# A change to a kernel

A Trainium2 kernel in Tile. Each change is traced through the code before it is run; then its result is given, and at the end why.

## The inputs

From the reference program:

~~~python
D_MODEL = 1024
BATCH = 1
SEQ = 128
DEPTH = 1
DEC_BATCH = 1
DEC_SEQ = 1024
PAST_LEN = 128
GRID_W = 64
MIX_WIDTH = D_MODEL
POOL_WIDTH = MIX_WIDTH // 2
LRU_WIDTH = MIX_WIDTH - POOL_WIDTH
IN_WIDTH = POOL_WIDTH + 2 * LRU_WIDTH
POOL_WINDOWS = (2, 4, 8, 16)
POOL_GROUPS = len(POOL_WINDOWS)
POOL_GROUP_DIM = POOL_WIDTH // POOL_GROUPS
LRU_HEADS = 8
LRU_HEAD_DIM = LRU_WIDTH // LRU_HEADS
CONV_WIDTH = 4
CONV_LEFT = 2
LRU_C = 8.0
N_DIRS = 2
D_FF = ((8 * D_MODEL + 3 * 256 - 1) // (3 * 256)) * 256
N_MOD = 6
NORM_EPS = 1e-6
kernel_name = 'hymba_pool_rglru_prefix_dit_step'
_drawn_inputs = setup_inputs
def setup_inputs(seed: int = 0) -> dict:
    key = jax.random.key(seed)
    ks = jax.random.split(key, 24)
    f32 = jnp.float32
    nrm = lambda k, shape, s: jax.random.normal(k, shape, f32) * s
    a0 = jax.random.uniform(ks[20], (DEPTH, N_DIRS, LRU_WIDTH), f32, minval=0.9, maxval=0.999)
    s0 = a0 ** (1.0 / LRU_C)
    lam = jnp.log(s0) - jnp.log1p(-s0)
    return {
        'x_prompt': nrm(ks[0], (BATCH, SEQ, D_MODEL), 1.0),
        'x_sample': nrm(ks[1], (DEC_BATCH, DEC_SEQ, D_MODEL), 1.0),
        'c': nrm(ks[2], (DEC_BATCH, D_MODEL), 1.0),
        'state_lru': nrm(ks[3], (DEC_BATCH, DEPTH, N_DIRS, LRU_WIDTH), 0.5),
        'c_ctx': nrm(ks[4], (D_MODEL,), 1.0),
        'w_mod': nrm(ks[5], (DEPTH, D_MODEL, N_MOD * D_MODEL), D_MODEL ** -0.5),
        'b_mod': nrm(ks[6], (DEPTH, N_MOD * D_MODEL), 0.01),
        'norm_mix_pre': 1.0 + nrm(ks[7], (DEPTH, D_MODEL), 0.05),
        'norm_mix_post': 1.0 + nrm(ks[8], (DEPTH, D_MODEL), 0.05),
        'norm_ffn_pre': 1.0 + nrm(ks[9], (DEPTH, D_MODEL), 0.05),
        'norm_ffn_post': 1.0 + nrm(ks[10], (DEPTH, D_MODEL), 0.05),
        'w_in': nrm(ks[11], (DEPTH, D_MODEL, IN_WIDTH), D_MODEL ** -0.5),
        'w_pool': nrm(ks[12], (DEPTH, POOL_GROUPS, POOL_GROUP_DIM, POOL_GROUP_DIM), POOL_GROUP_DIM ** -0.5),
        'pool_scale': 1.0 + nrm(ks[13], (DEPTH, POOL_WIDTH), 0.1),
        'conv_w': nrm(ks[14], (DEPTH, CONV_WIDTH, LRU_WIDTH), CONV_WIDTH ** -0.5),
        'conv_b': nrm(ks[15], (DEPTH, LRU_WIDTH), 0.01),
        'lru_w_a': nrm(ks[16], (DEPTH, N_DIRS, LRU_HEADS, LRU_HEAD_DIM, LRU_HEAD_DIM), LRU_HEAD_DIM ** -0.5),
        'lru_b_a': nrm(ks[17], (DEPTH, N_DIRS, LRU_WIDTH), 0.01),
        'lru_w_x': nrm(ks[18], (DEPTH, N_DIRS, LRU_HEADS, LRU_HEAD_DIM, LRU_HEAD_DIM), LRU_HEAD_DIM ** -0.5),
        'lru_b_x': nrm(ks[19], (DEPTH, N_DIRS, LRU_WIDTH), 0.01),
        'lru_lambda': lam,
        'w_out': nrm(ks[21], (DEPTH, MIX_WIDTH, D_MODEL), MIX_WIDTH ** -0.5),
        'w_ffn_in': nrm(ks[22], (DEPTH, D_MODEL, 2 * D_FF), D_MODEL ** -0.5),
        'w_ffn_out': nrm(ks[23], (DEPTH, D_FF, D_MODEL), D_FF ** -0.5),
    }
def setup_inputs(seed=0):
    import zlib
    import numpy as np
    out = dict(_drawn_inputs(seed))
    spreads = {}
    factors = {'state_lru': 3.714,
     'b_mod': 3.214,
     'pool_scale': 2.99,
     'conv_b': 3.501,
     'lru_b_a': 45.719,
     'lru_b_x': 8.0}
    for name, (base, spread) in spreads.items():
        noise = np.random.default_rng([zlib.crc32(name.encode()), seed]).standard_normal(out[name].shape)
        drawn = base * np.exp(spread * noise) if base else spread * noise
        out[name] = __import__('jax').numpy.asarray(drawn.astype(out[name].dtype))
    for name, factor in factors.items():
        out[name] = (out[name] * factor).astype(out[name].dtype)
    return out
~~~

## The kernel

This version passes the check below. Parts that the changes do not touch are left out, as marked.

~~~python
from contextlib import ExitStack
import concourse.bass as bass
import concourse.tile as tile
from concourse import mybir
from concourse._compat import with_exitstack
F32 = mybir.dt.float32
F32R = mybir.dt.float32r
I32 = mybir.dt.int32
AF = mybir.ActivationFunctionType
OP = mybir.AluOpType
D = 1024
KT = 8
SEQ = 128
T = 1152
NT = 9
TG = 384
NG = 3
FF = 22
LT = 4
GRID = 64
WINDOWS = (2, 4, 8, 16)
EPS = 1e-6
NSLOT = 19
PITCH = 80
PADW = 152 + 16 * PITCH
VEC = {}
_o = 0
for _n, _w in (("bm1", 16), ("bm2", 16), ("g1", 8), ("g2", 8), ("cw", 16), ("cb", 4), ("ps", 4),
               ("lam", 8), ("ba", 8), ("bx", 8), ("st", 8), ("edge", 64)):
    VEC[_n] = (_o, _w)
    _o += _w
NVEC = _o
SEM = 0.15
DMA_RATE = 360e3
# ... lines 35 to 40 stand in the diff
        self.tile = None
        self.users = 0
        self.seq = None
    @property
# ... lines 45 to 48 left out
    def all(self):
        return [(self, i) for i in range(self.n)]
# ... lines 51 to 54 left out
class Sched:
    def __init__(self, counts):
        self.ops = []
        self.counts = counts
# ... lines 59 to 63 left out
    def op(self, engs, fn, r=(), w=(), tset=None, prio=None, lat=0.0):
        o = Op()
        o.idx = len(self.ops)
        o.engs = engs
        o.tag = self.tag
        o.fn = fn
        o.tset = tset
        o.prio = o.idx + self.shift if prio is None else prio
        o.lat = lat
        deps = set()
        bufs = []
        for k in r:
            if k in self.lastw:
                deps.add(self.lastw[k])
        for k in w:
            if k in self.lastw:
                deps.add(self.lastw[k])
            deps.update(self.lastr.get(k, ()))
        for k in r:
            self.lastr.setdefault(k, []).append(o)
        for k in w:
            self.lastw[k] = o
            self.lastr[k] = []
        for k in list(r) + list(w):
            if isinstance(k[0], Buf) and k[0] not in bufs:
                bufs.append(k[0])
                k[0].users += 1
        o.deps = deps - {o}
        o.bufs = bufs
        o.start = o.end = None
        self.ops.append(o)
        return o
    def run(self):
        order = {}
# ... lines 98 to 102 left out
        nxt = {t: 0 for t in order}
        free = {t: [0.0] * self.counts[t] for t in order}
        left = {}
        bend = {}
        engs = {}
# ... lines 108 to 115 left out
        for o in self.ops:
            nd[o] = len(o.deps)
            for d in o.deps:
                succ.setdefault(d, []).append(o)
# ... lines 120 to 122 left out
        for b in {b for o in self.ops for b in o.bufs}:
            left[b] = b.users
        alive = set()
        cur_set = None
        dma_free = 0.0
        out = []
        n = len(self.ops)
# ... lines 130 to 136 stand in the diff
                    for d in o.deps:
                        x = d.end + lat_of(d.eng, e)
                        if x > t:
                            t = x
                    ok = True
# ... lines 142 to 175 stand in the diff
                cur_set = o.tset[0]
            o.eng = e
            o.start = t
            if e == "SP":
                s = max(t + 0.6, dma_free)
                dma_free = s + dur
                engs[e] = t + 0.1
                o.end = dma_free + DMA_LAT - 0.6
            else:
                o.end = t + dur
                engs[e] = o.end
            o.end += o.lat
# ... lines 188 to 194 stand in the diff
                left[b] -= 1
                if not left[b]:
                    free[b.tag].append(bend[b] + SEM)
                    free[b.tag].sort()
            for e2, _ in o.engs:
                cand[e2].remove(o)
            for s in succ.get(o, ()):
                nd[s] -= 1
                if not nd[s]:
                    enq(s)
            out.append(o)
        return out
def lat_of(a, b):
# ... lines 208 to 216 stand in the diff
    return (("ACT", cp(n, ps) + 0.093 * ptr),)
def c_dve(n, fast=False, ptr=0):
    return (("DVE", 0.068 + n * (0.52 if fast else 1.042) / 1000 + 0.067 * ptr),)
def c_any(n, ps=False):
    return c_act(n, ps) + c_dve(n, not ps)
SIG, EXP, SQ, GEL, SIL, TANH = ("sig",), ("exp",), ("sqrt",), ("gelu",), ("silu",), ("sig", "exp", "gelu", "silu")
@with_exitstack
def kernel_body(ctx: ExitStack, tc: tile.TileContext, x, cT, vec, rows, w_modA, w_modB, w_in, w_gate,
                      w_pool, w_out, w_fi, w_fo, y, st_out):
    nc = tc.nc
    const = ctx.enter_context(tc.tile_pool(name="const", bufs=1))
    sp = ctx.enter_context(tc.tile_pool(name="slots", bufs=1))
# ... lines 229 to 240 stand in the diff
        def fn(e):
            k = {a: (b() if callable(b) else b) for a, b in kw.items()}
            nc.scalar.activation(dst(), src(), func, **k)
        return S.op(c_act(n, ps, ptr), fn, r, w, tset)
    def anycopy(dst, src, w, r, n, ps=False, engs=None):
        def fn(e):
            if e == "ACT":
                nc.scalar.activation(dst(), src(), AF.Copy)
            else:
                nc.vector.tensor_copy(dst(), src())
        return S.op(engs or c_any(n, ps), fn, r, w)
# ... lines 252 to 259 left out
    def dve(fn, w, r, n, fast=False, ptr=0):
        return S.op(c_dve(n, fast, ptr), lambda e: fn(), r, w)
    def tt(dst, a, b, w, r, n, op=OP.mult):
        return dve(lambda: nc.vector.tensor_tensor(dst(), a(), b(), op=op), w, r, n)
# ... lines 264 to 267 left out
    def pool(fn, w, r, dur):
        return S.op((("POOL", dur),), lambda e: fn(), r, w)
# ... lines 270 to 272 left out
    class Unit:
        def __init__(self, src, tag="ring"):
            raw = sb("raw", "raw", (128, 1024))
            dma(lambda: raw.t, lambda: src, raw.all(), [], 524288)
            self.h = h = sb("uh", tag, (128, 1024), F32R)
            self.l = l = sb("ul", tag, (128, 1024), F32R)
            split(lambda: raw.t, lambda: h.t, lambda: l.t, h.all(), l.all(), raw.all(), 1024)
    def rsqrt_mean(ss):
        r = tiny("r")
        a = sb("a", "tiny", (128, 2), n=2)
        act(lambda: a.t[:, 0:1], lambda: ss.t[:, 0:1], [a[0]], ss.all(), AF.Sqrt, 1, tset=SQ, scale=1.0 / D,
            bias=epsc)
        dve(lambda: nc.vector.tensor_scalar(a.t[:, 1:2], ss.t[:, 0:1], -0.5 / D, -0.5 * EPS, op0=OP.mult, op1=OP.add),
            [a[1]], ss.all(), 1)
        def fn():
            nc.vector.reciprocal(r.t[:, 0:1], a.t[:, 0:1])
            nc.vector.scalar_tensor_tensor(r.t[:, 1:2], r.t[:, 0:1], a.t[:, 1:2], r.t[:, 0:1],
                                           op0=OP.mult, op1=OP.mult)
            nc.vector.scalar_tensor_tensor(r.t[:, 0:1], r.t[:, 1:2], 1.5, r.t[:, 0:1], op0=OP.add, op1=OP.mult)
        S.op((("DVE", 0.6),), lambda e: fn(), a.all(), r.all())
# ... lines 293 to 298 stand in the diff
    LO = const.tile([128, KT, T], F32R, name="LO")
    sT = const.tile([128, KT, 2, 16], F32, name="sT")
    s1 = const.tile([128, KT, 2], F32, name="s1")
    b1 = const.tile([128, KT, 2], F32, name="b1")
    s2 = const.tile([128, KT, 2], F32, name="s2")
    b2 = const.tile([128, KT, 2], F32, name="b2")
    sm = const.tile([128, 8, 6], F32, name="sm")
    stT = const.tile([128, 2, LT], F32, name="stT")
    gdram = dram.tile([2, 2, D], F32, name="gdram")
    x1d = dram.tile([T, D], F32, name="x1d")
# ... lines 309 to 312 left out
    def V(name):
        o, w = VEC[name]
        return vt[:, o:o + w]
    VK = [("vt",)]
    dma(lambda: cv, lambda: cT, [("cv",)], [], 8192)
# ... lines 318 to 323 stand in the diff
        tset=SIL)
    xs = {}
    def load_x(t):
        xt = sb("xt", shape=(128, D))
        dma(lambda: xt.t, lambda: x[t * 128:(t + 1) * 128], xt.all(), [], 524288)
        return xt
    def load_modA(q):
        ts = []
        for i in range(4):
            w = sb("wm", "f", (128, 2, 2, 256))
            dma(lambda w=w, i=i: w.t, lambda i=i: w_modA[q, :, 2 * i:2 * i + 2], w.all(), [], 524288)
# ... lines 335 to 341 stand in the diff
        r = rsqrt_mean(ss)
        dve(lambda: nc.vector.tensor_scalar(xn.t, xt.t, r.t[:, 0:1], None, op0=OP.mult), xn.all(),
            xt.all() + r.all(), 1024, True, 1)
        for g in range(2):
            pt = bank("pt")
            def tr(g=g, pt=pt):
                for i in range(4):
                    k = 4 * g + i
                    nc.tensor.transpose(pt.t[:, i * 128:(i + 1) * 128], xn.t[:, k * 128:(k + 1) * 128], ident)
            pe(tr, pt.all(), xn.all() + [("id",)], 0.43)
# ... lines 352 to 357 stand in the diff
                for i in range(4):
                    d, p = stage[4 * g + i].t[:, t * 128:(t + 1) * 128], pt.t[:, i * 128:(i + 1) * 128]
                    if e == "ACT":
                        nc.scalar.activation(d, p, AF.Copy)
                    else:
                        nc.vector.tensor_copy(d, p)
# ... lines 364 to 369 stand in the diff
                for kt in (2 * i, 2 * i + 1):
                    for j in range(4):
                        kind, kk = divmod(j, 2)
                        nc.tensor.matmul(pm.t[32 * j:32 * j + 32, 0:128], sT[:, kt].rearrange("p a b -> p (a b)"),
                                         ws[i].t[:, kt % 2, kind, kk * 128:(kk + 1) * 128],
                                         start=kt == 0, stop=kt == KT - 1)
            pe(fn, pm.all(), ws[i].all() + [("sT",)], 0.33)
        mr = sb("mr", "mr", (128, 256))
        anycopy(lambda: mr.t[:, 0:128], lambda: pm.t[:, 0:128], mr.all(), pm.all(), 128, True)
        pt = bank("pt")
        pe(lambda: nc.tensor.transpose(pt.t[:, 0:128], mr.t[:, 0:128], ident), pt.all(), mr.all() + [("id",)], 0.2)
        o, _ = VEC["bm1"]
        ks = slice(2 * q, 2 * q + 2)
        def fin():
            pv = pt.t[:, 0:128].rearrange("p (a b v r) -> p a b v r", a=2, b=2, v=2)[:, :, :, :, 0]
            bm = vt[:, o:o + 16].rearrange("p (a k) -> p a k", a=2)[:, :, ks]
            nc.vector.tensor_tensor(s1[:, ks], pv[:, 1], bm[:, 1, :, None].to_broadcast([128, 2, 2]), op=OP.add)
            g = V("g1")[:, ks]
            nc.vector.scalar_tensor_tensor(s1[:, ks], s1[:, ks], 1.0, g[:, :, None].to_broadcast([128, 2, 2]),
                                           op0=OP.add, op1=OP.mult)
# ... lines 390 to 395 stand in the diff
            dve(lambda a=a, b=b, v=v: nc.vector.tensor_scalar(
                stage[k].t[:, a:b], stage[k].t[:, a:b], s1[:, k, v:v + 1], b1[:, k, v:v + 1],
                op0=OP.mult, op1=OP.add), sk, [("mod1", k // 2)], b - a, True, 2)
        c = slice(tg * TG, (tg + 1) * TG)
        split(lambda: stage[k].t[:, c], lambda: HT[:, k, c], lambda: LO[:, k, c], K("H", [k], TT(tg)),
              K("L", [k], TT(tg)), sk, TG)
# ... lines 402 to 407 stand in the diff
                wh = u.h.t[:, k * 128:(k + 1) * 128]
                wl = u.l.t[:, k * 128:(k + 1) * 128]
                for i, (w, src) in enumerate(((wh, HT), (wh, LO), (wl, HT))):
                    for tg in tgs:
                        mm(ps[tg].t[:, :TG], w, src[:, k, tg * TG:(tg + 1) * TG],
                           k == 0 and i == 0, k == KT - 1 and i == 2)
            pe(fn, [b for tg in tgs for b in ps[tg].all()], u.h.all() + u.l.all() + K("H", [k], ts) + K("L", [k], ts),
               0.48 * len(tgs))
    us = {}
    def evac_x(j, tg, p):
# ... lines 418 to 428 left out
        else:
            anycopy(lambda: u.t[:, 5 + tg * TG:5 + (tg + 1) * TG], lambda: p.t[:, :TG], [u[tg]], p.all(), TG, True)
    mix = {}
    def evac(m, tg, p):
        if m < 4:
            evac_x(m, tg, p)
        else:
# ... lines 436 to 443 stand in the diff
    wu = {m: None for m in range(12)}
    wu[0] = Unit(w_in[0])
    for t in range(3):
        stage_x(t)
# ... lines 448 to 454 stand in the diff
            for m in M0[1:]:
                wu[m] = Unit(w_in[m])
            for t in range(3, 6):
                xs[t] = load_x(t)
        if q < 3:
            wmq.append(load_modA(q + 1))
# ... lines 461 to 463 left out
        for tg in range(2):
# ... lines 465 to 471 left out
        for tg in range(2):
# ... lines 473 to 478 left out
        pend[m][2] = bank()
        gemm_in(wu[m], pend[m], range(KT), (2,))
        evac(m, 2, pend[m][2])
    ls, e_, z_, zz, q_, ncl = (sm[:, :, i] for i in range(6))
    cl = ls
# ... lines 484 to 491 left out
    def lsig2():
        nc.gpsimd.tensor_tensor(z_, z_, e_, op=OP.mult)
        nc.gpsimd.tensor_tensor(zz, z_, z_, op=OP.mult)
        nc.gpsimd.tensor_scalar(q_, zz, 1.0 / 17, 1.0 / 15, op0=OP.mult, op1=OP.add)
        for n in (13, 11, 9, 7, 5, 3, 1):
            nc.gpsimd.tensor_tensor(q_, q_, zz, op=OP.mult)
            nc.gpsimd.tensor_scalar(q_, q_, 1.0 / n, None, op0=OP.add)
        nc.gpsimd.tensor_tensor(q_, q_, z_, op=OP.mult)
        nc.gpsimd.tensor_scalar(q_, q_, 2.0, None, op0=OP.mult)
        nc.gpsimd.tensor_tensor(ls, ls, q_, op=OP.subtract)
    pool(lsig2, [("ls",)], [("e",), ("z",), ("zz",)], 5.0)
    def lsig3():
        nc.vector.tensor_scalar(ncl, ls, -8.0, 0.0, op0=OP.mult, op1=OP.max)
        nc.vector.tensor_scalar(cl, ncl, -1.0, None, op0=OP.mult)
# ... lines 506 to 511 stand in the diff
        for (a, b), o in zip(SEG, (0, 3)):
            act(lambda a=a, b=b, o=o: xb.t[:, a:b], lambda a=a, b=b, o=o: u.t[:, o + a + 2:o + b + 2], xb.all(),
                u.all() + VK, AF.Identity, b - a, ptr=2, bias=V("cb")[:, j:j + 1], scale=cw[:, 2:3])
            for k in (0, 1, 3):
                dve(lambda a=a, b=b, o=o, k=k: nc.vector.scalar_tensor_tensor(
                    xb.t[:, a:b], u.t[:, o + a + k:o + b + k], cw[:, k:k + 1], xb.t[:, a:b],
                    op0=OP.mult, op1=OP.add), xb.all(), u.all(), b - a, ptr=1)
        xh = sb("xh", dt=F32R)
        xl = sb("xl", dt=F32R)
        split(lambda: xb.t, lambda: xh.t, lambda: xl.t, xh.all(), xl.all(), xb.all(), T)
        raw = sb("graw", "raw", (128, 1024))
        dma(lambda: raw.t[:, :512], lambda: w_gate[j], raw.all(), [], 262144)
# ... lines 524 to 530 stand in the diff
                wc = slice((2 * d + ax) * 128, (2 * d + ax + 1) * 128)
                o = sb("ri", n=3)
                (it if ax else rt)[d] = o
                bias = V("bx" if ax else "ba")[:, d * 4 + j:d * 4 + j + 1]
                for tg in range(NG):
                    c = slice(tg * TG, (tg + 1) * TG)
                    p = bank("pt")
                    def g(c=c, p=p, wc=wc):
                        mm(p.t[:, :TG], gh.t[:, wc], xh.t[:, c], True, False)
                        mm(p.t[:, :TG], gh.t[:, wc], xl.t[:, c], False, False)
                        mm(p.t[:, :TG], gl.t[:, wc], xh.t[:, c], False, True)
# ... lines 542 to 589 stand in the diff
        raw = sb("praw", "raw", (128, 1024))
        dma(lambda: raw.t[:, :512], lambda: w_pool, raw.all(), [], 262144)
        ph = sb("ph", "gw", (128, 512), F32R)
        pl = sb("pl", "gw", (128, 512), F32R)
        split(lambda: raw.t[:, :512], lambda: ph.t, lambda: pl.t, ph.all(), pl.all(), raw.all(), 512)
        pw["h"], pw["l"] = ph, pl
# ... lines 596 to 601 stand in the diff
            nc.gpsimd.memset(X.t[:, 0:8], 0.0)
            nc.gpsimd.memset(X.t[:, 136:152], 0.0)
            nc.gpsimd.memset(X.t[:, 152:].rearrange("p (r c) -> p r c", c=PITCH)[:, :, GRID:], 0.0)
        pool(z, [X[3]], [], 0.4)
        def ev(m, tg, p):
            if tg == 0:
                copy2(((lambda: X.t[:, 8:136], lambda: p.t[:, 0:128]),
                       (lambda: rows_of(X.t, 0, 4), lambda: p.t[:, 128:384].rearrange("p (r c) -> p r c", c=GRID))),
                      [X[0]], p.all())
            else:
# ... lines 612 to 626 stand in the diff
        mix[g] = mx
        def edges():
            el, er = vt[:, e0:e0 + hw], vt[:, e0 + 8:e0 + 8 + hw - 1]
            nc.vector.tensor_tensor(W.t[:, 8:8 + hw], W.t[:, 8:8 + hw], el, op=OP.mult)
            wl = rows_of(W.t, 0, 16)
            nc.vector.tensor_tensor(wl[:, :, 0:hw], wl[:, :, 0:hw], el[:, None, :].to_broadcast([128, 16, hw]),
                                    op=OP.mult)
            if hw > 1:
                nc.vector.tensor_tensor(W.t[:, 137 - hw:136], W.t[:, 137 - hw:136], er, op=OP.mult)
                nc.vector.tensor_tensor(wl[:, :, GRID + 1 - hw:], wl[:, :, GRID + 1 - hw:],
                                        er[:, None, :].to_broadcast([128, 16, hw - 1]), op=OP.mult)
# ... lines 638 to 647 left out
        split(lambda: mx.t, lambda: mh.t, lambda: ml.t, mh.all(), ml.all(), mx.all(), T)
        wc = slice(g * 128, (g + 1) * 128)
        for tg in range(NG):
            c = slice(tg * TG, (tg + 1) * TG)
            p = bank("pt")
            def f(c=c, p=p):
                mm(p.t[:, :TG], pw["h"].t[:, wc], mh.t[:, c], True, False)
                mm(p.t[:, :TG], pw["h"].t[:, wc], ml.t[:, c], False, False)
                mm(p.t[:, :TG], pw["l"].t[:, wc], mh.t[:, c], False, True)
            pe(f, p.all(), pw["h"].all() + pw["l"].all() + mh.all() + ml.all(), 0.48)
# ... lines 658 to 667 stand in the diff
                def fn(raw=raw, kt=kt):
                    for j in range(4):
                        nc.tensor.matmul(pm.t[32 * j:32 * j + 32, 0:256], sT[:, kt].rearrange("p a b -> p (a b)"),
                                         raw.t[:, j * 256:(j + 1) * 256], start=kt == 0, stop=kt == KT - 1)
                pe(fn, pm.all(), raw.all() + [("sT",)], 0.25)
            mr = sb("mr2", "mr", (128, 256))
            anycopy(lambda: mr.t, lambda: pm.t[:, 0:256], mr.all(), pm.all(), 256, True)
            pt = bank("pt")
            def tr():
                for b in range(2):
                    nc.tensor.transpose(pt.t[:, b * 128:(b + 1) * 128], mr.t[:, b * 128:(b + 1) * 128], ident)
# ... lines 679 to 697 left out
            S.op((("DVE", 0.67),), lambda e: rowfn(), mr.all() + rt.all(), gr.all())
            for jj in range(2):
                for v in range(2):
                    p0 = 32 * jj + 16 * v
                    c0 = jj * 512 + hf * 256
                    dma(lambda v=v, c0=c0: gdram[grp, v:v + 1, c0:c0 + 256], lambda p0=p0, gr=gr: gr.t[p0:p0 + 1, :],
                        [("gd", grp, v, jj, hf)], gr.all(), 1024)
        half(0)
        half(1)
    def g_rows(grp, v, tag="s"):
        g = sb("grow", tag, shape=(128, D))
# ... lines 709 to 721 stand in the diff
    dma(lambda: st_out, lambda: stT.rearrange("p a b -> p (a b)"), [("sto",)],
# ... lines 723 to 733 stand in the diff
                for n in range(2):
                    mm(ps[n].t, a[:, k, c], w.t[:, n * 512:(n + 1) * 512], first and i == 0, last and i == 2)
# ... lines 736 to 741 stand in the diff
        xt = load_x(t)
        s = sb("s", shape=(128, D))
        ss2 = tiny("ss2")
        for n in range(2):
            act(lambda n=n: s.t[:, n * 512:(n + 1) * 512], lambda n=n: ps[n].t, s.all() + ss2.all(), ps[n].all(),
                AF.Square, 512, True, accum_out=lambda n=n: ss2.t[:, n:n + 1])
        ss = tiny("ss")
        tt(lambda: ss.t[:, 0:1], lambda: ss2.t[:, 0:1], lambda: ss2.t[:, 1:2], ss.all(), ss2.all(), 1, OP.add)
# ... lines 750 to 758 left out
        def consume(g, pt):
            def fn(e):
                for i in range(4):
                    k = 4 * g + i
                    p = pt.t[:, i * 128:(i + 1) * 128]
                    if e == "ACT":
                        nc.scalar.activation(hf.t[:, k], p, AF.Identity, bias=b2[:, k, v:v + 1],
                                             scale=s2[:, k, v:v + 1])
                    else:
                        nc.vector.tensor_scalar(hf.t[:, k], p, s2[:, k, v:v + 1], b2[:, k, v:v + 1],
                                                op0=OP.mult, op1=OP.add)
            S.op((("ACT", 1.38), ("DVE", 1.28)), fn, pt.all() + [("mod2", a, b) for a in range(2) for b in range(2)],
                 [hf[4 * g + i] for i in range(4)])
        norm_T(xt, consume, s)
# ... lines 773 to 794 stand in the diff
        for tg in range(NG):
# ... lines 796 to 802 stand in the diff
            c = slice(tg * TG, (tg + 1) * TG)
            tt(lambda c=c: sg.t[:, c], lambda c=c: sg.t[:, c], lambda tg=tg: pup[tg].t[:, :TG], [sg[tg]],
               pup[tg].all(), TG)
        gh = sb("gh", "u" if f == FF - 1 else "s", dt=F32R)
        gl = sb("gl", "u" if f == FF - 1 else "s", dt=F32R)
        split(lambda: sg.t[:, :T], lambda: gh.t, lambda: gl.t, gh.all(), gl.all(), sg.all(), T)
        gs[f] = (gh, gl)
    acc = {}
    un = {}
# ... lines 812 to 823 stand in the diff
                    def fn(f=f, ps=ps, tk=tk, ns=ns):
                        gh, gl = gs[f]
                        for i, (a, w) in enumerate(((gh, un[f].h), (gh, un[f].l), (gl, un[f].h))):
                            for n in ns:
                                mm(ps[n].t, a.t[:, tk], w.t[:, n * 512:(n + 1) * 512],
                                   f == fs[0] and i == 0, f == fs[-1] and i == 2)
                    pe(fn, [k for n in ns for k in ps[n].all()],
                       gs[f][0].all() + gs[f][1].all() + un[f].h.all() + un[f].l.all(), 0.64 * len(ns))
            if first:
                acc[t] = sb("acc", shape=(128, D), n=2)
            for n in range(2):
                nn = slice(n * 512, (n + 1) * 512)
                a = acc[t]
                if first:
                    anycopy(lambda a=a, nn=nn: a.t[:, nn], lambda n=n, ps=ps: ps[n].t, [a[n]], ps[n].all(), 512, True)
                else:
                    tt(lambda a=a, nn=nn: a.t[:, nn], lambda a=a, nn=nn: a.t[:, nn], lambda n=n, ps=ps: ps[n].t,
                       [a[n]], ps[n].all(), 512, OP.add)
            if last:
# ... lines 843 to 848 stand in the diff
        x1 = sb("x1", "raw", shape=(128, D), n=2)
        dma(lambda: x1.t, lambda: x1d[t * 128:(t + 1) * 128], x1.all(), [("x1d", t)], 524288)
        a = acc[t]
        junk = sb("jk", "ring", shape=(128, D), n=2)
        H2 = [slice(0, 512), slice(512, 1024)]
        ss = sb("ss", "tiny", (128, 2), n=2)
        if t < NT - 1:
            act(lambda: junk.t, lambda: a.t, junk.all() + [ss[0]], a.all(), AF.Square, 1024,
# ... lines 857 to 863 left out
        for n, c in enumerate(H2) if t == NT - 1 else ((None, slice(0, 1024)),):
            ak, xk = (a.all(), x1.all()) if n is None else ([a[n]], [x1[n]])
            w = c.stop - c.start
            dve(lambda c=c: nc.vector.scalar_tensor_tensor(a.t[:, c], a.t[:, c], r.t[:, 0:1], G2[v].t[:, c],
                                                           op0=OP.mult, op1=OP.mult),
                ak, r.all() + G2[v].all(), w, ptr=1)
            tt(lambda c=c: x1.t[:, c], lambda c=c: x1.t[:, c], lambda c=c: a.t[:, c], xk, ak, w, OP.add)
            dma(lambda c=c: y[t * 128:(t + 1) * 128, c], lambda c=c: x1.t[:, c], [("y", t, n)], xk, 512 * w)
    ffn_in(0)
# ... lines 873 to 882 stand in the diff
        globals()["DEBUG"](order)
    for o in order:
        o.fn(o.eng)
def _pack(i):
    import numpy as np
    def f(n):
        a = np.asarray(i[n])
        return a[0] if n not in ("c_ctx",) else a
# ... lines 891 to 899 left out
    for g, w in enumerate(WINDOWS):
        hw = w // 2
# ... lines 902 to 918 left out
    for grp, (b, n) in enumerate(((bm[2], f("norm_mix_post")), (bm[5], f("norm_ffn_post")))):
# ... lines 920 to 935 left out
    w_fo = f("w_ffn_out").reshape(FF, 128, D)
# ... lines 937 to 939 left out
def kernel(**inputs):
# ... lines 941 to 946 left out
    for n, a in packed.items():
        arrays["in_" + n] = a
        args.append(nc.dram_tensor("in_" + n, a.shape, mybir.dt.from_np(a.dtype), kind="ExternalInput").ap())
    args.append(nc.dram_tensor("out_y", (T, D), F32, kind="ExternalOutput").ap())
    args.append(nc.dram_tensor("out_st", (128, 8), F32, kind="ExternalOutput").ap())
# ... lines 952 to 955 left out
    st = np.asarray(r.results[0]["out_st"]).reshape(128, 2, LT).transpose(1, 2, 0).reshape(1, 1, 2, 512)
    return (yv[:SEQ].reshape(1, SEQ, D), yv[SEQ:].reshape(1, T - SEQ, D), np.ascontiguousarray(st))
~~~

## The check

Each version is built for the chip and then run in the instruction-level simulator with its race detector on. The run must end, and the outputs must be finite and agree with the reference within bounds. A version can fail by a data race, a semaphore race, a deadlock, NaN or inf, wrong values, a read of memory that it has not written, or a refusal by the build. The simulator fills memory that was never written with NaN and refuses most reads of bytes that still belong to an earlier tile. Tile gives a tile its slot at its first write; tiles of one tag take their slots in the order in which the code first writes them, while other ready work may be reordered; a deadlock over slots is found when the kernel is built.

## Change 1, to the kernel above

~~~diff
--- before.py
+++ after.py
@@ -35,6 +35,8 @@
 DMA_LAT = 2.1
 TABLE = 1.283
 TABLE_PEN = 400
+DMA_AHEAD = 2.0
+TABLE_WAIT = 1.0
 class Buf:
     def __init__(self, sched, tag, make, n=1):
         self.s, self.tag, self.make, self.n = sched, tag, make, n
@@ -130,7 +132,7 @@
         while len(out) < n:
             best = None
             for e, lst in cand.items():
-                ef = engs.get(e, 0.0)
+                ef = max(engs.get(e, 0.0), dma_free - DMA_AHEAD) if e == "SP" else engs.get(e, 0.0)
                 eb = None
                 for o in lst:
                     t = ef
@@ -142,34 +144,36 @@
                     need = {}
                     for b in o.bufs:
                         if b not in alive:
-                            i = need.get(b.tag, 0)
-                            seq = b.seq
-                            p = nxt[b.tag] + i
-                            fl = free[b.tag]
-                            if p >= len(seq) or i >= len(fl):
-                                ok = False
+                            need.setdefault(b.tag, []).append(b)
+                    for tag, bs in need.items():
+                        fl = free[tag]
+                        i = nxt[tag]
+                        seq = order[tag]
+                        skipped = got = 0
+                        while got < len(bs):
+                            b = seq[i]
+                            if b in bs:
+                                got += 1
+                            elif b not in alive:
+                                skipped += 1
+                            i += 1
+                            if skipped + got > len(fl):
                                 break
-                            need[b.tag] = i + 1
-                            if fl[i] > t:
-                                t = fl[i]
+                        if got < len(bs) or skipped + got > len(fl):
+                            ok = False
+                            break
+                        t = max(t, fl[skipped + got - 1])
                     if not ok:
                         continue
-                    for tag, c in need.items():
-                        if any(b not in seq_part for b in o.bufs if b not in alive and b.tag == tag
-                               for seq_part in (o_seq(b, nxt, c),)):
-                            ok = False
-                            break
-                    if not ok:
-                        continue
-                    pen = TABLE_PEN if (e == "ACT" and o.tset and cur_set not in o.tset) else 0
-                    key = (t, o.prio + pen)
+                    sw = e == "ACT" and o.tset and cur_set not in o.tset
+                    key = (t + TABLE_WAIT if sw else t, o.prio + (TABLE_PEN if sw else 0))
                     if eb is None or key < eb[0]:
-                        eb = (key, o, e)
+                        eb = (key, o, e, t)
                 if eb is not None and (best is None or eb[0] < best[0]):
                     best = eb
             if best is None:
                 raise RuntimeError("stuck at op %d of %d" % (len(out), n))
-            (t, _), o, e = best
+            _, o, e, t = best
             dur = dict(o.engs)[e]
             if e == "ACT" and o.tset and cur_set not in o.tset:
                 dur += TABLE
@@ -188,7 +192,9 @@
             for b in o.bufs:
                 if b not in alive:
                     alive.add(b)
-                    nxt[b.tag] += 1
+                    seq = order[b.tag]
+                    while nxt[b.tag] < len(seq) and seq[nxt[b.tag]] in alive:
+                        nxt[b.tag] += 1
                     free[b.tag].sort()
                     free[b.tag].pop(0)
                 bend[b] = max(bend.get(b, 0.0), o.end)
@@ -208,9 +214,6 @@
     if a == b:
         return 0.13 if a == "DVE" else 0.04 if a == "ACT" else 0.0
     return 0.22 if "PE" in (a, b) else 0.15
-def o_seq(b, nxt, c):
-    p = nxt[b.tag]
-    return b.seq[p:p + c]
 def cp(n, ps=False):
     return (0.051 if ps else 0.093) + n / 1200.0
 def c_act(n, ps=False, ptr=0):
@@ -229,12 +232,16 @@
     psp = ctx.enter_context(tc.tile_pool(name="ps", bufs=1, space=bass.MemoryType.PSUM))
     dram = ctx.enter_context(tc.tile_pool(name="dram", bufs=1, space=bass.MemoryType.DRAM))
     ctx.enter_context(tc.manual_schedule())
-    counts = {"s": 16, "f": 4, "ring": 6, "raw": 3, "u": 3, "gw": 2, "mr": 2, "tiny": 24, "ps": 6, "pt": 2}
+    counts = {"s": 16, "f": 4, "ring": 6, "raw": 3, "u": 3, "gw": 2, "mr": 2, "tiny": 24, "ps": 5, "pt": 2, "pm": 1}
     S = Sched(counts)
     def sb(name, tag="s", shape=(128, T), dt=F32, n=1):
         return S.buf(tag, lambda: sp.tile(list(shape), dt, name=name, tag=tag, bufs=counts[tag]), n)
     def bank(tag="ps"):
         return S.buf(tag, lambda: psp.tile([128, 512], F32, name=tag, tag=tag, bufs=counts[tag]))
+    cyc = [0]
+    def cbank():
+        cyc[0] += 1
+        return bank("pm" if cyc[0] % 6 == 0 else "ps")
     def tiny(name="ti"):
         return sb(name, "tiny", (128, 2))
     def act(dst, src, w, r, func=AF.Copy, n=None, ps=False, tset=None, ptr=0, **kw):
@@ -293,6 +300,7 @@
         return r
     cv = const.tile([128, KT, 2], F32, name="cv")
     vt = const.tile([128, NVEC], F32, name="vt")
+    ones = const.tile([128, 1], F32, name="ones")
     epsc = const.tile([128, 1], F32, name="epsc")
     ident = const.tile([128, 128], F32, name="ident")
     HT = const.tile([128, KT, T], F32R, name="HT")
@@ -318,6 +326,7 @@
     dma(lambda: vt, lambda: vec, VK, [], 86016)
     jp = sb("jp", "u", (128, 128), I32)
     pool(lambda: nc.gpsimd.iota(jp.t, pattern=[[1, 128]], base=0, channel_multiplier=-1), jp.all(), [], 0.3)
+    pool(lambda: nc.gpsimd.memset(ones, 1.0), [("ones",)], [], 0.05)
     pool(lambda: nc.gpsimd.memset(epsc, EPS), [("epsc",)], [], 0.05)
     dve(lambda: nc.vector.tensor_scalar(ident, jp.t, 0.0, None, op0=OP.is_equal), [("id",)], jp.all(), 128)
     act(lambda: sT, lambda: cv[:, :, :, None].to_broadcast([128, KT, 2, 16]), [("sT",)], [("cv",)], AF.Silu, 256,
@@ -335,7 +344,7 @@
             ts.append(w)
         return ts
     def norm_T(xt, consume, xn=None):
-        xn = xn or sb("xn", "u", (128, D))
+        xn = xn or sb("xn", "s", (128, D))
         ss = tiny("ss")
         act(lambda: xn.t, lambda: xt.t, xn.all() + ss.all(), xt.all() + [("epsc",)], AF.Square, 1024,
             accum_out=lambda: ss.t[:, 0:1])
@@ -352,6 +361,7 @@
             consume(g, pt)
     stage = [sb(f"st{k}", n=NT) for k in range(KT)]
     def stage_x(t):
+        S.tag = f"x{t}"
         xt = xs.pop(t)
         def consume(g, pt):
             def fn(e):
@@ -364,6 +374,7 @@
             S.op((("ACT", 0.65), ("DVE", 0.8)), fn, pt.all(), [stage[4 * g + i][t] for i in range(4)])
         norm_T(xt, consume)
     def mod_quarter(q, ws):
+        S.tag = f"modq{q}"
         pm = bank("pt")
         for i in range(4):
             def fn(i=i):
@@ -390,6 +401,7 @@
             nc.vector.tensor_tensor(b1[:, ks], pv[:, 0], bm[:, 0, :, None].to_broadcast([128, 2, 2]), op=OP.add)
         S.op((("DVE", 0.3),), lambda e: fin(), pt.all() + VK, [("mod1", q)])
     def make_h(k, tg):
+        S.tag = f"h{k}{tg}"
         parts = [(0, 128, 0), (128, 384, 1)] if tg == 0 else [(tg * TG, (tg + 1) * TG, 1)]
         sk = [stage[k][t] for t in TT(tg)]
         for a, b, v in parts:
@@ -402,6 +414,7 @@
     def mm(out, lhsT, rhs, first, last):
         nc.tensor.matmul(out, lhsT, rhs, start=first, stop=last)
     def gemm_in(u, ps, ks, tgs):
+        S.tag = S.tag if S.tag[:2] in ("ff", "un") else "m0"
         ts = [t for tg in tgs for t in TT(tg)]
         for k in ks:
             def fn(k=k, lo=0):
@@ -436,8 +449,7 @@
             if m not in mix:
                 mix[m] = sb(f"mix{m}", n=3)
             g = mix[m]
-            act(lambda: g.t[:, tg * TG:(tg + 1) * TG], lambda: p.t[:, :TG], [g[tg]], p.all(), AF.Gelu_apprx_tanh, TG,
-                True, GEL)
+            anycopy(lambda: g.t[:, tg * TG:(tg + 1) * TG], lambda: p.t[:, :TG], [g[tg]], p.all(), TG, True)
     for t in range(3):
         xs[t] = load_x(t)
     wmq = [load_modA(0)]
@@ -448,7 +460,7 @@
     pend = {}
     M0 = (0, 4, 1)
     for m in M0:
-        pend[m] = {0: bank(), 1: bank()}
+        pend[m] = {0: bank(), 1: bank("pm" if m == M0[2] else "ps")}
     for q in range(4):
         mod_quarter(q, wmq[q])
         if q == 0:
@@ -506,6 +518,7 @@
     S.op((("DVE", 0.3),), lambda e: lsig3(), [("ls",)], [("cl",)])
     SEG = ((0, 128), (128, T))
     def lru(j):
+        S.tag = f"lru{j}"
         u = us.pop(j)
         xb = sb("xb")
         cw = V("cw")[:, 4 * j:4 * j + 4]
@@ -524,7 +537,6 @@
         gh = sb("gh", "gw", (128, 512), F32R)
         gl = sb("gl", "gw", (128, 512), F32R)
         split(lambda: raw.t[:, :512], lambda: gh.t, lambda: gl.t, gh.all(), gl.all(), raw.all(), 512)
-        hs = []
         rt, it = {}, {}
         for d in range(2):
             for ax in range(2):
@@ -542,48 +554,55 @@
                     pe(g, p.all(), gh.all() + gl.all() + xh.all() + xl.all(), 0.48)
                     act(lambda o=o, c=c: o.t[:, c], lambda p=p: p.t[:, :TG], [o[tg]], p.all() + VK, AF.Sigmoid, TG,
                         True, SIG, 1, bias=bias)
+        av = {}
         for d in range(2):
-            r, ig = rt[d], it[d]
-            i8 = d * 4 + j
-            a = sb("a")
-            hs.append(lru_dir(j, d, r, ig, a, i8, xb))
-        tt(lambda: hs[0].t, lambda: hs[0].t, lambda: hs[1].t, hs[0].all(), hs[1].all(), T, OP.add)
-        return hs[0]
-    def lru_dir(j, d, r, ig, a, i8, xb):
-        act(lambda: a.t, lambda: r.t, a.all(), r.all() + [("cl",)], AF.Exp, T, tset=EXP, ptr=1,
-            scale=cl[:, i8:i8 + 1])
-        act(lambda: r.t, lambda: r.t, r.all(), [("cl",)], AF.Tanh, T, tset=TANH, ptr=1, scale=ncl[:, i8:i8 + 1])
-        sq = sb("sq")
-        def square(e):
-            if e == "ACT":
-                nc.scalar.activation(sq.t, a.t, AF.Square)
-            else:
-                nc.vector.tensor_tensor(sq.t, a.t, a.t, op=OP.mult)
-        S.op(c_act(T) + c_dve(T), square, a.all(), sq.all())
-        dve(lambda: nc.vector.scalar_tensor_tensor(r.t, sq.t, 1.0, r.t, op0=OP.add, op1=OP.mult), r.all(), sq.all(), T)
-        act(lambda: r.t, lambda: r.t, r.all(), [], AF.Sqrt, T, tset=SQ)
-        tt(lambda: ig.t, lambda: ig.t, lambda: xb.t, ig.all(), xb.all(), T)
-        tt(lambda: ig.t, lambda: ig.t, lambda: r.t, ig.all(), r.all(), T)
-        h = r
-        def scan():
-            for s, (lo, hi) in enumerate(SEG):
-                init = V("st")[:, i8:i8 + 1] if s else 0.0
-                sl = slice(lo, hi) if d == 0 else slice(hi - 1, lo - 1 if lo else None, -1)
-                nc.vector.tensor_tensor_scan(h.t[:, sl], a.t[:, sl], ig.t[:, sl], init, op0=OP.mult, op1=OP.add)
-            fc = 127 if d == 0 else 0
-            nc.vector.tensor_copy(stT[:, d, j:j + 1], h.t[:, fc:fc + 1])
-        S.op((("DVE", 1.5),), lambda e: scan(), a.all() + ig.all() + VK, h.all() + [("stT", d, j)])
-        return h
+            r, i8 = rt[d], d * 4 + j
+            a = av[d] = sb("a")
+            act(lambda a=a, r=r: a.t, lambda r=r: r.t, a.all(), r.all() + [("cl",)], AF.Exp, T, tset=EXP, ptr=1,
+                scale=cl[:, i8:i8 + 1])
+            act(lambda r=r: r.t, lambda r=r: r.t, r.all(), [("cl",)], AF.Tanh, T, tset=TANH, ptr=1,
+                scale=ncl[:, i8:i8 + 1])
+            sq = sb("sq")
+            def square(e, sq=sq, a=a):
+                if e == "ACT":
+                    nc.scalar.activation(sq.t, a.t, AF.Square)
+                else:
+                    nc.vector.tensor_tensor(sq.t, a.t, a.t, op=OP.mult)
+            S.op(c_act(T) + c_dve(T), square, a.all(), sq.all())
+            dve(lambda r=r, sq=sq: nc.vector.scalar_tensor_tensor(r.t, sq.t, 1.0, r.t, op0=OP.add, op1=OP.mult),
+                r.all(), sq.all(), T)
+            ig = it[d]
+            tt(lambda ig=ig: ig.t, lambda ig=ig: ig.t, lambda: xb.t, ig.all(), xb.all(), T)
+        for d in range(2):
+            r = rt[d]
+            act(lambda r=r: r.t, lambda r=r: r.t, r.all(), [], AF.Sqrt, T, tset=SQ)
+        for d in range(2):
+            r, ig, a, i8 = rt[d], it[d], av[d], d * 4 + j
+            tt(lambda ig=ig: ig.t, lambda ig=ig: ig.t, lambda r=r: r.t, ig.all(), r.all(), T)
+            def scan(d=d, h=r, a=a, ig=ig, i8=i8):
+                for s, (lo, hi) in enumerate(SEG):
+                    init = V("st")[:, i8:i8 + 1] if s else 0.0
+                    sl = slice(lo, hi) if d == 0 else slice(hi - 1, lo - 1 if lo else None, -1)
+                    nc.vector.tensor_tensor_scan(h.t[:, sl], a.t[:, sl], ig.t[:, sl], init, op0=OP.mult, op1=OP.add)
+                fc = 127 if d == 0 else 0
+                nc.vector.tensor_copy(stT[:, d, j:j + 1], h.t[:, fc:fc + 1])
+            S.op((("DVE", 1.5),), lambda e, f=scan: f(), a.all() + ig.all() + VK, r.all() + [("stT", d, j)])
+        tt(lambda: rt[0].t, lambda: rt[0].t, lambda: rt[1].t, rt[0].all(), rt[1].all(), T, OP.add)
+        return rt[0]
     def full_unit(m, ev=evac):
+        S.tag = f"unit{m}"
         if wu[m] is None:
             wu[m] = Unit(w_in[m])
         ps = {tg: bank() for tg in range(NG)}
-        gemm_in(wu[m], ps, range(KT), range(NG))
-        for tg in range(NG):
-            ev(m, tg, ps[tg])
+        for tgs in ((0, 1), (2,)):
+            gemm_in(wu[m], ps, range(KT), tgs)
+            for tg in tgs:
+                ev(m, tg, ps[tg])
         wu[m] = None
     def fin(j, hsum):
+        S.tag = f"fin{j}"
         m = mix[4 + j]
+        act(lambda: m.t, lambda: m.t, m.all(), [], AF.Gelu_apprx_tanh, T, tset=GEL)
         tt(lambda: m.t, lambda: m.t, lambda: hsum.t, m.all(), hsum.all(), T)
     pw = {}
     def load_pool_w():
@@ -596,6 +615,7 @@
     def rows_of(t, r0, r1):
         return t[:, 152:].rearrange("p (r c) -> p r c", c=PITCH)[:, r0:r1, :GRID]
     def pool_unit(g):
+        S.tag = f"pool{g}"
         w = WINDOWS[g]
         X = sb("X", "u", (128, PADW), n=4)
         def z():
@@ -612,15 +632,27 @@
                 anycopy(lambda: rows_of(X.t, 6 * tg - 2, 6 * tg + 4),
                         lambda: p.t[:, :TG].rearrange("p (r c) -> p r c", c=GRID), [X[tg]], p.all(), TG, True)
         full_unit(8 + g, ev)
+        S.tag = f"pool{g}"
         lo, hi = 0, PADW
         prev = X
-        for lev in range(g + 1):
+        if g < 2:
+            for lev in range(g + 1):
+                W = sb("W", "u", (128, PADW))
+                s, sr = (1, 0) if lev == 0 else (WINDOWS[lev - 1] // 2,) * 2
+                lo, hi = lo + s, hi - sr
+                tt(lambda W=W, lo=lo, hi=hi: W.t[:, lo:hi], lambda p=prev, lo=lo, hi=hi, s=s: p.t[:, lo - s:hi - s],
+                   lambda p=prev, lo=lo, hi=hi, s=sr: p.t[:, lo + s:hi + s], W.all(), prev.all(), PADW, OP.add)
+                prev = W
+        else:
+            C = sb("C", "u", (128, PADW), n=2)
+            pool(lambda: nc.gpsimd.memset(C.t[:, 0:1], 0.0), [C[0]], [], 0.05)
+            dve(lambda: nc.vector.tensor_tensor_scan(C.t[:, 1:], ones.to_broadcast([128, PADW - 1]),
+                                                     X.t[:, :PADW - 1], 0.0, op0=OP.mult, op1=OP.add),
+                [C[1]], X.all() + [("ones",)], PADW)
             W = sb("W", "u", (128, PADW))
-            s, sr = (1, 0) if lev == 0 else (WINDOWS[lev - 1] // 2,) * 2
-            lo, hi = lo + s, hi - sr
-            tt(lambda W=W, lo=lo, hi=hi: W.t[:, lo:hi], lambda p=prev, lo=lo, hi=hi, s=s: p.t[:, lo - s:hi - s],
-               lambda p=prev, lo=lo, hi=hi, s=sr: p.t[:, lo + s:hi + s], W.all(), prev.all(), PADW, OP.add)
-            prev = W
+            hw = w // 2
+            tt(lambda: W.t[:, hw:PADW - hw], lambda: C.t[:, 2 * hw:], lambda: C.t[:, :PADW - 2 * hw],
+               W.all(), C.all(), PADW, OP.subtract)
         e0 = VEC["edge"][0] + 16 * g
         hw = w // 2
         mx = sb(f"mix{g}", n=3)
@@ -658,10 +690,11 @@
             act(lambda c=c: mx.t[:, c], lambda p=p: p.t[:, :TG], [mx[tg]], p.all() + VK, AF.Identity, TG, True, ptr=1,
                 scale=V("ps")[:, g:g + 1])
     def mod_group(grp):
+        S.tag = f"modg{grp}"
         rt = sb("rows", shape=(128, 2, 512))
         dma(lambda: rt.t[0:64], lambda: rows[grp], rt.all(), [], 262144)
         def half(hf):
-            pm = bank("pt")
+            pm = bank("pm")
             for kt in range(KT):
                 raw = sb("mraw", "f", (128, 1024))
                 dma(lambda raw=raw, kt=kt: raw.t, lambda kt=kt: w_modB[grp, hf, kt], raw.all(), [], 524288)
@@ -709,13 +742,14 @@
         dma(lambda: g.t, lambda: gdram[grp, v:v + 1, :].to_broadcast([128, D]), g.all(),
             [("gd", grp, v, jj, hf) for jj in range(2) for hf in range(2)], 524288)
         return g
+    mod_group(0)
     for j in range(4):
         for m in (j, 4 + j):
             if m not in M0:
                 full_unit(m)
         fin(j, lru(j))
-        if j in (1, 2):
-            mod_group(j - 1)
+        if j == 0:
+            mod_group(1)
     load_pool_w()
     for g in (3, 2, 1, 0):
         pool_unit(g)
@@ -723,11 +757,13 @@
         [("stT", d, j) for d in range(2) for j in range(4)], 4096)
     KO = (4, 5, 6, 3, 7, 2, 1, 0)
     wo = {}
+    S.tag = "wo"
     for k in KO:
         wo[k] = Unit(w_out[k], tag="ring" if k in KO[:2] else "f" if k in KO[2:4] else "s")
         split(lambda k=k: mix[k].t, lambda k=k: HT[:, k], lambda k=k: LO[:, k], K("H", [k], range(NT)),
               K("L", [k], range(NT)), mix[k].all(), T)
     def gemm_out_mm(k, t, ps, first, last):
+        S.tag = f"gout{t}"
         c = slice(t * 128, (t + 1) * 128)
         def fn():
             for i, (a, w) in enumerate(((HT, wo[k].h), (HT, wo[k].l), (LO, wo[k].h))):
@@ -736,6 +772,7 @@
         pe(fn, ps[0].all() + ps[1].all(), wo[k].h.all() + wo[k].l.all() + K("H", [k], [t]) + K("L", [k], [t]), 1.28)
     G1 = {}
     def post_mix(t, ps):
+        S.tag = f"post{t}"
         v = 1 if t else 0
         if v not in G1:
             G1[v] = g_rows(0, v)
@@ -773,22 +810,23 @@
         c = slice(t * 128, (t + 1) * 128)
         split(lambda: hf.t, lambda: HT[:, :, c], lambda: LO[:, :, c], K("H", range(KT), [t]),
               K("L", range(KT), [t]), hf.all(), 1024)
-    pg = {t: (bank(), bank()) for t in range(3)}
+    pg = {t: (cbank(), cbank()) for t in range(3)}
     for i, k in enumerate(KO):
         for t in range(3):
             gemm_out_mm(k, t, pg[t], i == 0, i == KT - 1)
     for t in range(3):
         post_mix(t, pg[t])
     for t in range(3, NT):
-        ps = (bank(), bank())
+        ps = (cbank(), cbank())
         for i, k in enumerate(KO):
             gemm_out_mm(k, t, ps, i == 0, i == KT - 1)
         post_mix(t, ps)
     gs = {}
     def ffn_in(f):
+        S.tag = f"ffi{f}"
         ug = Unit(w_fi[f, 0])
         uu = Unit(w_fi[f, 1])
-        pgate = {tg: bank() for tg in range(NG)}
+        pgate = {tg: cbank() for tg in range(NG)}
         for tgs in ((0, 1), (2,)) if f == 0 else (range(NG),):
             gemm_in(ug, pgate, range(KT), tgs)
         sg = sb("sg", "u", (128, PADW), n=3)
@@ -796,7 +834,7 @@
             c = slice(tg * TG, (tg + 1) * TG)
             act(lambda c=c: sg.t[:, c], lambda tg=tg: pgate[tg].t[:, :TG], [sg[tg]], pgate[tg].all(), AF.Silu, TG,
                 True, SIL)
-        pup = {tg: bank() for tg in range(NG)}
+        pup = {tg: cbank() for tg in range(NG)}
         for tgs in ((0, 1), (2,)) if f == 0 else (range(NG),):
             gemm_in(uu, pup, range(KT), tgs)
         for tg in range(NG):
@@ -812,12 +850,15 @@
     chunks = [(f, f + 1) for f in range(0, 18, 2)] + [(18, 19, 20, 21)]
     def fo_units(fs):
         for f in fs:
-            un[f] = Unit(w_fo[f], tag="ring" if f >= 20 else "f")
+            if f not in un:
+                un[f] = Unit(w_fo[f], tag="ring" if f >= 20 else "f")
     def ffn_out(fs):
+        S.tag = f"ffo{fs[0]}"
         first, last = fs[0] == 0, fs[-1] == FF - 1
         for t in range(NT):
             tk = slice(t * 128, (t + 1) * 128)
-            ps = (bank(), bank())
+            pt_ = not last or t % 2 == 0
+            ps = (bank("pt"), bank("pt")) if pt_ else (bank(), bank())
             tail = t == NT - 1 and last
             for ns in ((0,), (1,)) if tail else ((0, 1),):
                 for f in fs:
@@ -843,6 +884,7 @@
                 final(t)
     G2 = {}
     def final(t):
+        S.tag = f"final{t}"
         v = 1 if t else 0
         if v not in G2:
             G2[v] = g_rows(1, v, "raw")
@@ -873,10 +915,11 @@
     ffn_in(1)
     nf = 2
     for fs in chunks:
-        fo_units(fs)
+        fo_units(fs[:2])
         while nf <= min(fs[-1] + 1, FF - 1):
             ffn_in(nf)
             nf += 1
+        fo_units(fs)
         ffn_out(fs)
     order = S.run()
     if globals().get("DEBUG"):
~~~

### Trace

1. Hunks in order.
   - Constants `DMA_AHEAD`, `TABLE_WAIT` are added, and SP's earliest time in `run` changes.
   - The slot test in `run` lets a buffer be opened ahead of earlier ones of its tag. `nxt` then skips opened buffers, and `o_seq` goes.
   - `counts`: `ps` 6 to 5, new `pm` 1; `cbank()` is added.
   - Const tile `ones` [128,1] and its memset are added.
   - `xn` moves from tag `u` to `s`.
   - `S.tag` labels are added in many functions.
   - Gelu leaves the PSUM evacuation and runs in `fin`.
   - `pend` puts one bank in `pm`.
   - `lru` absorbs `lru_dir`, with both directions phased.
   - `full_unit` splits its token groups.
   - `pool_unit` for g of 2 and 3 uses a prefix scan `C` in tag `u`.
   - `mod_group` uses `pm` and moves earlier.
   - `ffn_out` uses `pt` banks; the order of `fo_units` changes.

2. Does the new slot test let the emitted program deadlock? An op with n buffers of a tag needs `skipped + got <= len(fl)`, so after opening one, at least as many slots stay free as unopened buffers precede it. Opening a preceding one lowers both numbers together. The first unfinished op in program order therefore finds its slot whenever plain program order fits. Each slot returns to `free` only after its last user is in `out`, and the emission `for o in order: o.fn(o.eng)` follows `out`. Every wait then points backward in emission order, and no cycle arises from this.

3. Could the index loop run off `seq`, or a buffer lie below `nxt`? `nxt` advances only `while ... seq[nxt] in alive`, so every unopened buffer is at or after it, and the loop stops once all of `bs` are found. The result tuple is now `(key, o, e, t)`, unpacked as `_, o, e, t = best`; comparisons use `eb[0]` only. `sw` changes the key but not the start `t`. The SP term changes modelled time only.

4. PSUM: 5 + 2 + 1 = 8 banks, as before. Startup holds `pend` for three units of two banks: `M0[2]` is 1, so `pend[1][1]` is `pm` and the other five are `ps`. Then `pend[m][2] = bank()` needs a free `ps`. The evacuation lines before it are left out, but the old six banks were all taken at that point as well, and unit 0's two are both `ps`.

5. `cbank` by hand: calls 1 to 5 give `ps`, call 6 gives `pm`. `pg` for t = 0..2 takes exactly 5 + 1 live banks. Rows 3 to 8 make calls 7 to 18, with `pm` at 12 and 18. Each `ffn_in` makes six calls, its last `pup` being `pm`. `mod_group` halves open and evacuate `pm` one after the other, and both groups are issued before `cbank` is used. Program order fits.

6. `ffn_out`: below the last chunk every t uses two `pt` banks, and t+1 waits for the evacuation of t. In the last chunk t = 0, 2, 4, 6, 8 use `pt` and odd t use `ps`. Each bank holds one accumulation group with its own start, so the zero-region clearing the Trainium skill gives under PSUM stays inside its group. The dependency `S.op` builds on the bank's keys orders matmul against reader.

7. `xn` in `s`: 4096 bytes fits the 4608-byte slot. Startup live set is eight `stage`, about three `xt`, one `xn`, one `mix4`: 13 of 16.

8. `lru` live `s` at j = 3: `mix4..7` (4), `xb`, four `ri`, two `a`, one `sq`: 12, with `xh` and `xl` making 14 even if still held. Lambdas in the loops bind `a=a, r=r, ig=ig, sq=sq`; the scan binds `d, h, a, ig, i8`. `rt` is local to one call, so the final add reads the right pair. Square reads `a`, the scan reads `a` and `ig` and writes `r`, and the declared keys agree. The Sqrt in place carries `r.all()` as a write, which brings the previous writer in as a dependency.

9. Gelu: `anycopy` writes `mix[m]` per token group; `fin` applies Gelu in place under `m.all()`, then multiplies by `hsum`. All 1152 columns are written first by tg 0, 1, 2. The function is the same, applied to the same fp32 values.

10. Prefix scan: `C[0]` = 0, `C[i+1]` = X[0]+...+X[i], with `ones` times the state plus X. PADW = 152 + 16·80 = 1432; input and output lengths are both 1431. `W[p] = C[p+hw] - C[p-hw]` for p from hw to PADW-hw, both operands 1432-2hw long. That sums X[p-hw..p+hw-1]. The old chain at w = 4: level 0 gives X[p-1]+X[p], level 1 gives X[p-2..p+1], which matches hw = 2.

11. Is any X byte unwritten? Memsets cover 0:8, 136:152 and row columns 64:80; evacuations cover 8:136 and rows 0-4, 4-10, 10-16. Everything to 1432 is covered, and `X.all()` includes the memset key `X[3]`. `C[0]` is memset by POOL and the subtract reads `C.all()`. `ones` has a memset and a key.

12. Does subtraction lose accuracy? Rounding errors before p-hw are common to both terms and cancel; only the 8 or 16 steps inside the window remain. With |C| near several hundred, each is about 1e-5, against window sums of a few units. That is far below a plausible bound, though the bound itself is unprinted.

13. Legality of the scan: all operands are SBUF fp32 from partition 0, so the different-quadrant hazard the Trainium skill describes for VectorE does not occur. A step-0 source is read only. `ones.to_broadcast` is called on a tile directly; `stT.rearrange` in the same kernel shows tiles take such view methods, while `to_broadcast` itself appears only on slices, a small remaining doubt. Tag `u`: X, C and W, at most three of three.

14. Lines 638 to 647, which consume the window sums, are left out. `edges` reads `W`, which both branches bind; `prev` stays X on the new branch, and no printed later line reads it.

15. `mod_group(0)` before the loop needs `sT`, `vt` and `ident`, all earlier. `gdram` is read through `("gd", ...)` keys afterwards. The last chunk of `fo_units`: 18 and 19 fill `f` with four tiles; 20 and 21 take four of six `ring` after the last `ffn_in`, leaving two for `jk`. `if f not in un` prevents a second load.

16. SBUF bytes: tagged slots 73728+16384+24576+12288+17184+4096+2048+768 = 151072; HT and LO 73728; other const about 2800. That is about 227.6 of 229.4 kB, and the total already stood there before. Growth is one [128,1] tile, at most 32 bytes after padding.

17. No fault was followed to a failure. The riskiest new access is the scan over all of X, closed by the memsets plus `X.all()`; the riskiest mechanism is out-of-order opening, closed by `skipped + got > len(fl)`. The remaining doubt lies in the left-out lines and the broadcast of a bare tile. The forecast is a pass.

Verdict before the run: it passes the check (chance of passing: 82 in 100).

### Result

The version passed the check.

## Why change 1 passed

A near version read memory that it had not written, or went out of bounds:

~~~text
RuntimeError: Attempt to read data for sbuf tensor W_2175 (id: 233) accessed memory that's potentially conflicting with
  - u_1064 (line 238, id: 134)
~~~

From that version to this one:

~~~diff
--- before.py
+++ after.py
@@ -645,11 +645,13 @@
                 prev = W
         else:
-            C = sb("C", "u", (128, PADW))
-            dve(lambda: nc.vector.tensor_tensor_scan(C.t, ones.to_broadcast([128, PADW]), X.t, 0.0,
-                                                     op0=OP.mult, op1=OP.add), C.all(), X.all() + [("ones",)], PADW)
+            C = sb("C", "u", (128, PADW), n=2)
+            pool(lambda: nc.gpsimd.memset(C.t[:, 0:1], 0.0), [C[0]], [], 0.05)
+            dve(lambda: nc.vector.tensor_tensor_scan(C.t[:, 1:], ones.to_broadcast([128, PADW - 1]),
+                                                     X.t[:, :PADW - 1], 0.0, op0=OP.mult, op1=OP.add),
+                [C[1]], X.all() + [("ones",)], PADW)
             W = sb("W", "u", (128, PADW))
-            lo, hi = w // 2 + 1, PADW - w // 2
-            tt(lambda: W.t[:, lo:hi], lambda: C.t[:, lo + w // 2 - 1:hi + w // 2 - 1],
-               lambda: C.t[:, lo - w // 2 - 1:hi - w // 2 - 1], W.all(), C.all(), PADW, OP.subtract)
+            hw = w // 2
+            tt(lambda: W.t[:, hw:PADW - hw], lambda: C.t[:, 2 * hw:], lambda: C.t[:, :PADW - 2 * hw],
+               W.all(), C.all(), PADW, OP.subtract)
         e0 = VEC["edge"][0] + 16 * g
         hw = w // 2
~~~

The narrowest place is the first written column of `W` for w = 16. `edges` starts reading at column 8: `nc.vector.tensor_tensor(W.t[:, 8:8 + hw], ...)`. This version writes `W.t[:, hw:PADW - hw]`, that is 8 to 1423, so column 8 is just covered. The printed row views end at 152 + 15·80 + 64 = 1416, also inside.

The near version had `lo, hi = w // 2 + 1, PADW - w // 2`, that is 9 to 1423. Column 8, the first prompt token, was never written, so it still held bytes of the earlier tile in that slot of tag `u`. The message says so: a read of `W_2175` meets `u_1064`. The reader is likely that line of `edges` for g = 3; for w = 8 the start was 5 and column 8 was written.

The start was 9 because the old `C` had no zero in front, so C[p-hw-1] does not exist at p = hw. The memset of `C.t[:, 0:1]` and the scan into `C.t[:, 1:]` supply it, giving `W[p] = C[p+hw] - C[p-hw]` from p = hw. The deciding rule, that most reads of bytes still holding an earlier tile are refused, this one included, comes from the check and the message. Stale bytes on a chip: not run.

The trace in hindsight. The forecast was right. One sentence of step 3 is false, without harm: "The SP term changes modelled time only". The choice `eb[0] < best[0]` compares `t`, and `out` follows that choice, so the term also moves DMAs in the emitted order; safety there rests on step 2. Step 10 came nearest to deciding it: "for p from hw to PADW-hw" is the written range, 8 to 1423 for w = 16. It never set that against the first read of `edges`, column 8, which is printed; step 14 notes only that both branches bind `W`, and step 17 names the scan over X as the riskiest access. So the tight boundary went unclosed. Step 12 rests on guessed magnitudes and an unprinted bound, steps 4 and 14 partly on left-out lines. Step 16's sum of about 227.6 kB is measured against 224 KiB; the Trainium skill's SBUF page gives about 208 KiB usable after the DMA-descriptor scratch, a limit to which, if the sum is right, the build did not hold this kernel. The result also settles the bare-tile `to_broadcast` for the builder.

To carry over. When a chain of shifted adds over a padded tile is replaced by a prefix-sum difference, compute the first and last column written for the widest window and set them against the first and last column that each later line reads.
